# A change to a kernel

A Trainium2 kernel in raw Bass. Each change is traced through the code before it is run; then its result is given, and at the end why.

## The inputs

From the reference program:

~~~python
D_MODEL = 1024
BATCH = 1
SEQ = 1024
DEPTH = 2
GRID_W = 64
Q_BLOCK = 128
HEAD_DIM = 64
N_HEADS_A = 8
N_KV_A = 2
N_HEADS_B = 4
MLA_Q_RANK = 192
MLA_KV_RANK = 128
MLA_NOPE = 64
MLA_ROPE = 32
MLA_V = 64
N_HEADS_C = 4
DIFF_QK = 32
DIFF_V = 64
D_FF = 2816
CONV_W = 3
ROPE_BASE = 10000.0
EPS = 1e-6
A_WIDTH = N_HEADS_A * HEAD_DIM + 2 * N_KV_A * HEAD_DIM
B_WIDTH = MLA_Q_RANK + MLA_KV_RANK + MLA_ROPE
C_WIDTH = 2 * N_HEADS_C * 2 * DIFF_QK + N_HEADS_C * DIFF_V
IN_WIDTH = A_WIDTH + B_WIDTH + C_WIDTH
MIX_WIDTH = N_HEADS_A * HEAD_DIM + N_HEADS_B * MLA_V + N_HEADS_C * DIFF_V
kernel_name = 'hybrid_parallel_heads_encoder'
_drawn_inputs = setup_inputs
def setup_inputs(seed: int = 0) -> dict:
    key = jax.random.key(seed)
    ks = jax.random.split(key, 21)
    def nrm(k, shape, scale):
        return scale * jax.random.normal(k, shape, jnp.float32)
    def gain(k, shape):
        return 1.0 + 0.02 * jax.random.normal(k, shape, jnp.float32)
    L = DEPTH
    return dict(
        x=jax.random.normal(ks[0], (BATCH, SEQ, D_MODEL), jnp.float32),
        norm_attn=gain(ks[1], (L, D_MODEL)),
        w_in=nrm(ks[2], (L, D_MODEL, IN_WIDTH), D_MODEL ** -0.5),
        q_norm_a=gain(ks[3], (L, HEAD_DIM)),
        k_norm_a=gain(ks[4], (L, HEAD_DIM)),
        q_a_norm_b=gain(ks[5], (L, MLA_Q_RANK)),
        w_uq_b=nrm(ks[6], (L, MLA_Q_RANK, N_HEADS_B * (MLA_NOPE + MLA_ROPE)), MLA_Q_RANK ** -0.5),
        kv_a_norm_b=gain(ks[7], (L, MLA_KV_RANK)),
        w_ukv_b=nrm(ks[8], (L, MLA_KV_RANK, N_HEADS_B * (MLA_NOPE + MLA_V)), MLA_KV_RANK ** -0.5),
        lambda_q1_c=nrm(ks[9], (L, DIFF_QK), 0.1),
        lambda_k1_c=nrm(ks[10], (L, DIFF_QK), 0.1),
        lambda_q2_c=nrm(ks[11], (L, DIFF_QK), 0.1),
        lambda_k2_c=nrm(ks[12], (L, DIFF_QK), 0.1),
        subln_c=gain(ks[13], (L, DIFF_V)),
        w_out=nrm(ks[14], (L, MIX_WIDTH, D_MODEL), MIX_WIDTH ** -0.5),
        norm_ffn=gain(ks[15], (L, D_MODEL)),
        w_up=nrm(ks[16], (L, D_MODEL, 2 * D_FF), D_MODEL ** -0.5),
        conv_w=nrm(ks[17], (L, CONV_W, 2 * D_FF), CONV_W ** -0.5),
        conv_b=nrm(ks[18], (L, 2 * D_FF), 0.01),
        w_down=nrm(ks[19], (L, D_FF, D_MODEL), D_FF ** -0.5),
        final_norm=gain(ks[20], (D_MODEL,)),
    )
def setup_inputs(seed=0):
    import zlib
    import numpy as np
    out = dict(_drawn_inputs(seed))
    spreads = {}
    factors = {'norm_attn': 2.745,
     'q_norm_a': 8.0,
     'k_norm_a': 8.0,
     'q_a_norm_b': 8.0,
     'kv_a_norm_b': 8.0,
     'lambda_q1_c': 4.842,
     'lambda_k1_c': 8.0,
     'subln_c': 5.061,
     'norm_ffn': 2.681,
     'conv_b': 5.476,
     'final_norm': 2.952}
    for name, (base, spread) in spreads.items():
        noise = np.random.default_rng([zlib.crc32(name.encode()), seed]).standard_normal(out[name].shape)
        drawn = base * np.exp(spread * noise) if base else spread * noise
        out[name] = __import__('jax').numpy.asarray(drawn.astype(out[name].dtype))
    for name, factor in factors.items():
        out[name] = (out[name] * factor).astype(out[name].dtype)
    return out
~~~

## The kernel

This version passes the check below. Parts that the changes do not touch are left out, as marked.

~~~python
from contextlib import ExitStack
import numpy as np
import concourse.bass as bass
from concourse import mybir
F32 = mybir.dt.float32
F32R = mybir.dt.float32r
F16 = mybir.dt.float16
ALU = mybir.AluOpType
ACT = mybir.ActivationFunctionType
AX = mybir.AxisListType
P = 128
L, T, D = 2, 1024, 1024
KT = D // P
TT = T // P
HALF = 512
HD = 64
NA, NKV, NB, NC = 8, 2, 4, 4
QR, KVR, NOPE, ROPE = 192, 128, 64, 32
CQK = 32
# ... lines 20 to 23 left out
GRID_W = 64
# ... lines 25 to 30 left out
NT = len(TILES)
CQ1 = QR - P
KR0, KR1 = CQ1, CQ1 + ROPE
ITEMS = [0, 1, 2, "uq", "ukv"] + list(range(3, NT))
NI = len(ITEMS)
A_TILES = [t for t in range(NT) if TILES[t][0] in ("aq", "ak")]
C_TILES = [t for t in range(NT) if TILES[t][0] in ("cq_", "ck_")]
JOBS = {0: [("sx", 0)], 2: [("scq", 0)], 3: [("sckv", 0)], 4: [("uq", 0), ("uq", 1), ("uq", 2)], 5: [("sa", 4), ("ukv", 0), ("ukv", 1)],
# ... lines 39 to 43 left out
SQUARED = [0, 1, 2] + A_TILES
OUTS = [1] + A_TILES
EVENTS = {3: [("z", 3)], 4: [("uq", 1), ("uq", 2), ("kr", 1)], 5: [("uq", 0), ("z", 5), ("ukv", 0), ("ukv", 1), ("z", 4)],
# ... lines 47 to 53 left out
SLOT_OF = [n % SLOTS if n < EARLY else n % 2 for n in range(len(EVENT_LIST))]
# ... lines 55 to 90 left out
def build(nc, x_in, first_gain, w_in, w_uq, w_ukv, w_out, w_up, w_down, vecs, consts, dist, rope_a, rope_b, out):
    def dram(name, shape):
        return nc.dram_tensor(name, shape, F32).ap()
    qa_d, ka_d = dram("qa_d", (2, NA * HD, T)), dram("ka_d", (2, NKV * HD, T))
# ... lines 95 to 97 left out
    v_d, vc_d = dram("v_d", (2, T, (NKV + NB) * HD)), dram("vc_d", (T, NC * HD))
    x_d = dram("x_d", (KT, P, T))
    ctx = ExitStack()
    with ctx:
        def sb(stack, name, shape, dt=F32):
            return stack.enter_context(nc.sbuf_tensor(name, shape, dt))
# ... lines 104 to 120 left out
        ch, cl = sb(ph1, "ch", [P, 3, T], F32R), sb(ph1, "cl", [P, 3, T], F32R)
        wqh, wql = sb(ph1, "wqh", [P, 2, 384], F32R), sb(ph1, "wql", [P, 2, 384], F32R)
# ... lines 123 to 139 left out
        nrm, osum = sb(ph2, "nrm", [P, HALF]), sb(ph2, "osum", [P, HALF])
        pth, ptl = sb(ph2, "pth", [P, NPT, HALF], F32R), sb(ph2, "ptl", [P, NPT, HALF], F32R)
# ... lines 142 to 144 left out
        ptf = sb(ph2, "ptf", [P, NPT, HALF])
# ... lines 146 to 155 left out
        ps = ctx.enter_context(nc.psum_tensor("ps", [P, 8, HALF], F32))
# ... lines 157 to 167 left out
        w_hi, w_lo, proj_done, z_ready = sem("w_hi"), sem("w_lo"), sem("proj_done"), sem("z_ready")
# ... lines 169 to 186 left out
            sem(n) for n in ("up_done", "u_ready", "tap_mid", "conv_done", "silu_done", "prod_done", "a_hi", "a_lo"))
        down_done, y_done = sem("down_done"), sem("y_done")
        half_squared, half_added = sem("half_squared"), sem("half_added")
        fin_ready, fin_trans, fin_copied, out_stored = sem("fin_ready"), sem("fin_trans"), sem("fin_copied"), [sem(f"out_stored{i}") for i in range(10)]
        def settle(eng):
            eng.sem_inc(settled[eng.engine.name], 1)
        def meet(eng, l, n):
            settle(eng)
            eng.drain().then_inc(fence, 1)
            eng.wait_ge(fence, l * 5 + 5 * n + 5)
        class Steps:
            def __init__(self, eng, s):
                self.eng, self.s, self.base, self.n = eng, s, 0, 0
            def __call__(self, ins):
                self.n += 1
                ins.then_inc(self.s, 1)
                self.eng.wait_ge(self.s, self.base + self.n)
            def enter(self, i, loop, first=0):
                was = (self.base, self.n)
                self.base, self.n = (i - first) * STEPS[loop] + (self.base + self.n), 0
                return was
            def leave(self, was, loop, passes):
# ... lines 209 to 215 stand in the diff
        RINGS = [ring_dmas(max(n for n in range(len(EVENT_LIST)) if SLOT_OF[n] == p)) for p in range(SLOTS)]
        def event_no(kind, a):
            return EVENT_LIST.index((kind, a))
        def split_no(kind, a):
            return SPLITS.index((kind, a)) + 1
        def ring(kind, a, s):
            slot = SLOT_OF[event_no(kind, a)]
            return rg[:, 2 * slot + s, :] if slot < 2 else xr[:, 2 * (slot - 2) + s, :]
        def out_no(t):
            return OUTS.index(t) + 1
        def job_no(kind, a):
            return JOB_LIST.index((kind, a))
        FREED = [x for x in JOB_LIST if x not in SPLITS or x == ("uq", 0)]
        def free_no(kind, a):
            return FREED.index((kind, a)) + 1
        READY = [x for x in JOB_LIST if x[0] not in ("scq", "sckv", "sa")]
        NR = len(READY)
        def ready_no(kind, a):
            return READY.index((kind, a))
        def item_no(t):
            return ITEMS.index(t)
        stage = [z[:, 0, :], z[:, 1, :], e[:, 0, :], e[:, 1, :], ra[:, 0, :], ra[:, 1, :], rb_[:, 0, :], rb_[:, 1, :]]
# ... lines 238 to 240 left out
        def half(a, j):
            t, b = j % KT, j // KT
            return a[:, t, b * HALF:(b + 1) * HALF]
        def half_square(j):
            if j % KT == 0:
                return rstd[:, j // KT * HALF:(j // KT + 1) * HALF]
            return cv[:, j % 4 // 2, j % 2 * HALF:(j % 2 + 1) * HALF]
        def half_of(a, n):
            return a[:, n * HALF:(n + 1) * HALF]
# ... lines 250 to 317 left out
                step.leave(was, "dve quad", QUADS)
            for q in range(FT - QUAD * (1 + QUADS)):
                fn(1 + QUADS, q)
        def part_rows(x):
            low, high = slice(0, HD), slice(HD, P)
            return (low, high) if x["par"] == 0 else (high, low)
        def mix_at(t_, x):
            p0, c0 = HD * x["par"], x["half"] * HALF
            return t_[p0:p0 + HD, bass.ds(x["tile"], 1), c0:c0 + HALF].rearrange("p a n -> p (a n)")
        block = ctx.enter_context(nc.Block())
        @block.sync
        def _(sp):
            sp.dma_start(cst[:, :], consts).then_inc(const_loaded, 16)
            sp.dma_start(gain0[:, :], first_gain).then_inc(const_loaded, 16)
            for m in range(TT):
                sp.dma_start(stage[m], x_in[m * P:(m + 1) * P, :]).then_inc(x_in_full[m], 16)
            def raw_load(l, n, wait=True):
                row = l
                if wait:
                    sp.wait_ge(w_lo, l * NI + n - 1)
                    settle(sp)
# ... lines 339 to 345 stand in the diff
                    sp.dma_start(w, w_in[bass.ds(row, 1), it, :, :].rearrange("a p n -> p (a n)")).then_inc(full, 16)
            for n in range(4):
                raw_load(0, n, wait=n >= 2)
            meet(sp, 0, 0)
            for l in range(L):
                sp.dma_start(vec[:, :], vecs[bass.ds(l, 1), :, :].rearrange("a p n -> p (a n)")).then_inc(vec_loaded, 16)
                for i in range(2):
                    sp.dma_start(ra[:, i, :], rope_a[i]).then_inc(rope_loaded, 16)
                    sp.dma_start(rb_[:, i, :], rope_b[i]).then_inc(rope_loaded, 16)
                sp.dma_start(x_d.rearrange("k p t -> p k t"), xT[:, :, :]).then_inc(x_stored, 16)
                def store_event(kind, a):
                    n = event_no(kind, a)
                    stored = ring_stored[SLOT_OF[n]]
                    if (kind, a) in WHOLE:
                        sp.wait_ge(job_free, l * len(FREED) + free_no(kind, a))
                        i = [t for t in range(NT) if TILES[t][0] == "vc"].index(a)
                        sp.dma_start(vc_d.rearrange("(m p) c -> p m c", p=P)[:, :, i * P:(i + 1) * P],
                                     ring(kind, a, 0).bitcast(F32).rearrange("p (m c) -> p m c", m=TT)).then_inc(stored, 16)
                        return
                    for s, ready in enumerate((split_hi, split_lo)):
                        sp.wait_ge(ready, l * len(SPLITS) + split_no(kind, a))
# ... lines 367 to 371 left out
                        elif kind == "uq":
# ... lines 373 to 383 left out
                def load_operands(hh):
                    group, h = head(hh)
                    st, full = stack[hh % 2], stack_full[hh % 2]
                    if hh >= 2:
                        sp.wait_ge(scores_done, l * NS + items_before(2 * hh - 2))
                    if group == "A":
                        for s in range(2):
                            sp.dma_start(st[0][s * HD:(s + 1) * HD, :].bitcast(F32), qa_d[s, h * HD:(h + 1) * HD, :]).then_inc(full, 16)
                            for c in range(2):
                                kv = h // (NA // NKV)
                                sp.dma_start(st[1 + s][c * HD:(c + 1) * HD, :].bitcast(F32), ka_d[s, kv * HD:(kv + 1) * HD, :]).then_inc(full, 16)
                    elif group == "B":
                        for s in range(2):
                            sp.dma_start(st[s][0:NOPE, :].bitcast(F32), qn_d[s, h * NOPE:(h + 1) * NOPE, :]).then_inc(full, 16)
                            sp.dma_start(st[s][NOPE:96, :].bitcast(F32), qr_d[s, h * ROPE:(h + 1) * ROPE, :]).then_inc(full, 16)
                            sp.dma_start(st[2 + s][0:NOPE, :].bitcast(F32), kn_d[s, h * NOPE:(h + 1) * NOPE, :]).then_inc(full, 16)
                            sp.dma_start(st[2 + s][NOPE:96, :].bitcast(F32), kr_d[s]).then_inc(full, 16)
                    else:
                        for i in range(2):
                            r0 = (2 * h + i) * CQK
                            for c in range(4):
                                rows = slice(c * CQK, (c + 1) * CQK)
                                sp.dma_start(st[2 * i][rows, :].bitcast(F32), qc_d[c % 2, r0:r0 + CQK, :]).then_inc(full, 16)
                                sp.dma_start(st[2 * i + 1][rows, :].bitcast(F32), kc_d[c // 2, r0:r0 + CQK, :]).then_inc(full, 16)
                def load_values(hh):
                    group, h = head(hh)
                    full = v_full[hh % 2]
                    if hh >= 2:
                        sp.wait_ge(av_done, l * (8 * NU) + 16 * (hh - 1) + AV_CREDIT)
                    if group == "C":
                        sp.dma_start(vfull[hh % 2][:, :, :], vc_d.rearrange("(m p) c -> p m c", p=P)[:, :, h // 2 * P:(h // 2 + 1) * P]).then_inc(full, 16)
                        return
                    c0 = (h // (NA // NKV) if group == "A" else NKV + h) * HD
                    for s in range(2):
                        sp.dma_start(vst[hh % 2][:, :, s * HD:(s + 1) * HD].bitcast(F32),
                                     v_d[s].rearrange("(m p) c -> p m c", p=P)[:, :, c0:c0 + HD]).then_inc(full, 16)
# ... lines 420 to 443 left out
                def load_out(t):
                    if t >= 2:
                        sp.wait_ge(up_lo, l * (KT + FT) + t - 1)
                    sp.dma_start(wslot(wraw, t % 2).rearrange("p (k n) -> p k n", k=KT),
                                 w_out[bass.ds(l, 1), :, t * P:(t + 1) * P].rearrange("a (k p) n -> p (a k) n", p=P)).then_inc(out_full[t % 2], 16)
                sp.wait_ge(w_lo, (l + 1) * NI)
# ... lines 450 to 460 left out
                def load_up(f):
                    sp.wait_ge(up_lo, l * (KT + FT) + KT + f)
                    v3 = wraw[:, :].rearrange("p (k c n) -> p k c n", k=KT, c=2)
                    for c in range(2):
                        sp.dma_start(v3[:, :, c, :], w_up[bass.ds(l, 1), :, bass.ds(f * P + c * FF, P)].rearrange("a (k p) n -> p (a k) n", p=P)).then_inc(up_full, 16)
                def load_down(g):
                    if not (isinstance(g, int) and g == 0):
                        sp.wait_ge(dn_lo, l * GROUPS + g)
                    sp.dma_start(draw[:, :, :], w_down[bass.ds(l, 1), bass.ds(g * (2 * P), 2 * P), :].rearrange("a (c p) n -> p (a c) n", p=P)).then_inc(dn_full, 16)
# ... lines 470 to 488 left out
                    for n in range(4):
                        raw_load(l + 1, n, wait=n >= 2)
                    meet(sp, l, 1)
                    settle(sp)
            for j in range(2 * KT):
                t, b = j % KT, j // KT
                sp.wait_ge(fin_copied, j + 1)
                sp.dma_start(out.rearrange("(m p) d -> p m d", p=P)[:, 4 * b:4 * b + 4, t * P:(t + 1) * P],
                             SCALED[j % len(SCALED)].rearrange("p (m d) -> p m d", m=4)).then_inc(out_stored[j % len(SCALED)], 16)
            for n, s in enumerate(out_stored):
                sp.wait_ge(s, 16 * len(range(n, 2 * KT, len(SCALED))))
        @block.gpsimd
        def _(pool):
            def add_squares(n0, s0, sq_bufs):
                for t in range(1, KT):
                    pool.wait_ge(x_squared, n0 + t + 1)
                    if t > 1:
                        pool.wait_ge(sq_added, s0 + t - 1)
                    pool.tensor_tensor(rstd[:, :], rstd[:, :], sq_bufs[t % len(sq_bufs)], ALU.add).then_inc(sq_added, 1)
            def lo_item(l, n):
                it, w = ITEMS[n], wslot(wraw, n % 2)
# ... lines 510 to 516 stand in the diff
                    pool.tensor_tensor(wslot(w0l, it % 2), w, wslot(w0h, it % 2).bitcast(F32), ALU.subtract).then_inc(w_lo, 1)
            for n in range(2):
                lo_item(0, n)
            pool.sem_inc(sq_added, KT - 1)
            meet(pool, 0, 0)
            for l in range(L):
                for n in range(2, NI):
                    lo_item(l, n)
                def scale_output(x):
                    rows = slice(HD * x["par"], HD * x["par"] + HD)
                    if x["group"] == "C":
                        return
                    pool.wait_ge(o_read, l * NAB + x["ab"] + 1 + O_CREDIT)
                    pool.wait_ge(norm_copied, l * NU + x["u"] + 1 + N_CREDIT)
                    pool.tensor_tensor(osum[rows, :], osum[rows, :], nrm[rows, :], ALU.mult).then_inc(o_ready, 1)
                    pool.wait_ge(o_ready, l * NU + x["u"] + 1 + O_CREDIT)
                def lo_mix(x):
                    rows = slice(HD * x["par"], HD * x["par"] + HD)
                    pool.wait_ge(mix_hi, l * NU + x["u"] + 1)
                    pool.tensor_tensor(mix_at(xgl, x), osum[rows, :], mix_at(xgh, x).bitcast(F32), ALU.subtract).then_inc(mix_lo, 1)
                    pool.wait_ge(mix_lo, l * NU + x["u"] + 1 + MIX_CREDIT)
                def mix_maps(x, q):
# ... lines 539 to 561 left out
                def lo_out(t):
                    pool.wait_ge(up_hi, l * (KT + FT) + t + 1)
                    pool.tensor_tensor(wslot(w0l, t % 2), wslot(wraw, t % 2), wslot(w0h, t % 2).bitcast(F32), ALU.subtract).then_inc(up_lo, 1)
# ... lines 565 to 572 left out
                def lo_up(f, par):
                    pool.wait_ge(up_hi, l * (KT + FT) + KT + f + 1)
                    pool.tensor_tensor(up_weights(par)[1][:, :], wraw[:, :], up_weights(par)[0][:, :].bitcast(F32), ALU.subtract).then_inc(up_lo, 1)
                def lo_down(g):
                    pool.wait_ge(dn_hi, l * GROUPS + g + 1)
                    pool.tensor_tensor(dnl[:, :, :], draw[:, :, :], dnh[:, :, :].bitcast(F32), ALU.subtract).then_inc(dn_lo, 1)
# ... lines 579 to 597 left out
            n = 0
            for j in range(2 * KT):
                if j % KT in (0, KT - 1):
                    continue
                pool.wait_ge(half_squared, j + 1)
                if n:
                    pool.wait_ge(half_added, n)
                pool.tensor_tensor(half_square(j // KT * KT), half_square(j // KT * KT), half_square(j), ALU.add).then_inc(half_added, 1)
                n += 1
        @block.scalar
        def _(act):
            def gained(t, gain, final):
                act.wait_ge(*final)
                act.activation(xgh[:, t, :], xT[:, t, :], ACT.Identity, scale=gain[:, t:t + 1]).then_inc(xg_hi, 1)
            def square(t, final, s0, *bufs):
                act.wait_ge(*final)
                if t > len(bufs):
                    act.wait_ge(sq_added, s0 + t - len(bufs))
                act.activation(rstd[:, :] if t == 0 else bufs[t % len(bufs)], xT[:, t, :], ACT.Square).then_inc(x_squared, 1)
            def hi_item(l, n, wait=True):
                it, w = ITEMS[n], wslot(wraw, n % 2)
# ... lines 619 to 625 stand in the diff
                    if wait:
                        act.wait_ge(proj_done, l * NT + it - 1)
                    act.activation(wslot(w0h, it % 2), w, ACT.Copy).then_inc(w_hi, 1)
            act.wait_ge(const_loaded, 32)
            for t in range(KT):
                if t < KT // 2:
                    act.wait_ge(x_final, t + 1)
                else:
                    act.wait_ge(xt_done, t + 1)
                act.activation(two(xgh[:, t, :]), first_banks(t), ACT.Identity, scale=gain0[:, t:t + 1]).then_inc(xg_hi, 1)
                if t >= KT // 2:
                    act.activation(two(xT[:, t, :]), first_banks(t), ACT.Copy).then_inc(xt_copied, 1)
                if t < 2:
                    hi_item(0, t, wait=False)
            for m in range(TT):
                act.wait_ge(x_in_full[m], 16)
                act.activation(stage[m], stage[m], ACT.Square, accum_out=xsum[:, m:m + 1]).then_inc(x_squared, 1)
            act.wait_ge(x_squared, TT)
            act.activation(xroot[:, :], xsum[:, :], ACT.Sqrt, bias=eps, scale=1.0 / D).then_inc(x_root, 1)
            meet(act, 0, 0)
            for l in range(L):
# ... lines 647 to 655 left out
                def hi_event(kind, a):
                    rows = slice(0, P)
                    if kind == "uq":
                        act.wait_ge(roped, l + 1)
                        src = e[:, 0, :]
                    elif kind == "kr":
                        act.wait_ge(out_ready, l * len(OUTS) + out_no(a))
                        src, rows = e[:, 1, :], slice(KR0, KR1)
# ... lines 664 to 670 left out
                    act.activation(ring(kind, a, 0)[rows, :], src[rows, :], ACT.Copy).then_inc(split_hi, 1)
                def job(kind, a):
# ... lines 673 to 678 left out
                    if kind == "sx" and l == 0:
                        act.activation(two(rstd[:, :]), src, ACT.Copy).then_inc(job_free, 1)
                    elif kind in ("sx", "scq", "sckv", "sa"):
# ... lines 682 to 692 left out
                        root(j, r[:, :], {"sx": 1.0 / D, "scq": 1.0 / QR, "sckv": 1.0 / KVR, "sa": 1.0 / HD}[kind])
                    elif kind == "uq" and a == 0:
                        act.activation(two(e[:, 0, :]), src, ACT.Copy, scale=SCALE_B).then_inc(job_free, 1)
                    elif kind == "uq":
                        ring_free(kind, a)
                        act.activation(two(ring(kind, a, 0)), src, ACT.Copy, scale=SCALE_B).then_inc(split_hi, 1)
                    elif kind == "ukv" and a < 2:
                        ring_free(kind, a)
                        act.activation(two(ring(kind, a, 0)), src, ACT.Copy).then_inc(split_hi, 1)
                    elif kind == "ukv":
                        act.wait_ge(split_lo, l * len(SPLITS) + (split_no("uq", 0) if a == 3 else split_no("kr", 1)))
                        act.activation(two(e[:, 3 - a, :]), src, ACT.Copy).then_inc(job_free, 1)
                    else:
# ... lines 706 to 708 left out
                        if (kind, a) in WHOLE:
                            act.activation(dst.bitcast(F32), s4, ACT.Copy).then_inc(job_free, 1)
                        else:
                            act.activation(dst, s4, ACT.Copy).then_inc(split_hi, 1)
# ... lines 713 to 731 left out
                for t in range(NT):
# ... lines 733 to 735 left out
                    if t == 5:
                        job("sa", 4)
                        hi_event("uq", 0)
# ... lines 739 to 751 left out
                    if t in SQUARED:
                        act.wait_ge(z_ready, l * NT + t + 1)
                        n, rows = SQUARED.index(t), CQ1 if t == 1 else P
                        if n:
                            act.wait_ge(sq_free, l * len(SQUARED) + n)
                        act.activation(sq[0:rows, :], (ckv if t == 2 else z[:, t % 2, :])[0:rows, :], ACT.Square).then_inc(sq_ready, 1)
                    if t - 1 in A_TILES:
                        hi_event("z", t - 1)
                def copy_norm(x):
                    act.wait_ge(norm_done, l * NU + x["u"] + 1)
                    act.wait_ge(o_ready, l * NU + x["u"] + O_CREDIT)
                    act.activation(nrm[:, :], ps[:, 7 - x["half"], :], ACT.Copy).then_inc(norm_copied, 1)
                def copy_part(x):
# ... lines 765 to 769 left out
                    act.activation(osum[there, :], ps[here, 6 + x["half"], :], ACT.Copy).then_inc(part_copied, 1)
                def hi_mix(x):
                    act.wait_ge(o_ready, l * NU + x["u"] + 1 + O_CREDIT)
                    rows = slice(HD * x["par"], HD * x["par"] + HD)
                    act.activation(mix_at(xgh, x), osum[rows, :], ACT.Copy).then_inc(mix_hi, 1)
                def act_unit(x, prev, nx, after):
                    for s in range(8):
# ... lines 777 to 784 left out
                        act.activation((ptf if x["group"] == "C" else pth)[:, s % NPT, :], ps[:, 4 + s % 2, :], ACT.Copy).then_inc(pt_hi, 1)
# ... lines 786 to 796 left out
                        if x["k"] == NU - 1 and s == 5:
                            act.wait_ge(c_stat, l * 2 + 2)
                            act.activation(croot[:, :], ps[:, 2, 0:4 * TT], ACT.Sqrt, bias=eps, scale=1.0 / HD).then_inc(c_root, 1)
                        if x["k"] == NU - 1 and s >= 6:
                            c = s - 6
                            act.wait_ge(c_inverted, l + 1)
                            act.activation(crep[c].rearrange("p (m n) -> p m n", n=HD), cinv[:, 2 * TT * c:2 * TT * (c + 1)].unsqueeze(2).to_broadcast([P, 2 * TT, HD]),
                                           ACT.Copy).then_inc(c_repeated, 1)
                def hi_out(t):
# ... lines 806 to 810 left out
                    act.activation(wslot(w0h, t % 2), wslot(wraw, t % 2), ACT.Copy).then_inc(up_hi, 1)
# ... lines 812 to 816 left out
                for c in range(2):
                    act.wait_ge(c_normed, l * 2 + c + 1)
                    act.activation(xgh[:, 6 + c, :], prob1b[:, c, :], ACT.Copy).then_inc(c_hi, 1)
                hi_mix(last)
                def hi_up(f, par):
# ... lines 822 to 826 left out
                    act.activation(up_weights(par)[0][:, :], wraw[:, :], ACT.Copy).then_inc(up_hi, 1)
                def hi_down(g):
# ... lines 829 to 833 left out
                    act.activation(down_weights(g)[0], draw[:, :, :], ACT.Copy).then_inc(dn_hi, 1)
# ... lines 835 to 850 left out
                def mid_tap(f, c):
# ... lines 852 to 854 left out
                    act.activation(cv[:, c, :], u[:, c, 1:T + 1], ACT.Identity,
                                   scale=vec[:, bass.ds(f + (V_CONV + 2 * FT + c * FT), 1)],
                                   bias=vec[:, bass.ds(f + (V_CONV + 6 * FT + c * FT), 1)]).then_inc(tap_mid, 1)
# ... lines 858 to 860 left out
                def hi_a(m, q):
# ... lines 862 to 864 left out
                    act.activation(ah[:, q, :], cv[:, 0, :], ACT.Copy).then_inc(a_hi, 1)
# ... lines 866 to 905 left out
        def _(dve):
# ... lines 907 to 911 left out
            def lo_gained(t, n, gain):
                dve.wait_ge(xg_hi, n)
                dve.scalar_tensor_tensor(xgl[:, t, :], xT[:, t, :], gain[:, t:t + 1], xgh[:, t, :].bitcast(F32),
                                         ALU.mult, ALU.subtract).then_inc(xg_lo, 1)
# ... lines 916 to 919 left out
            def first_lo(t):
# ... lines 921 to 924 left out
                dve.scalar_tensor_tensor(two(xgl[:, t, :]), first_banks(t), gain0[:, t:t + 1], two(xgh[:, t, :].bitcast(F32)),
                                         ALU.mult, ALU.subtract).then_inc(xg_lo, 1)
# ... lines 927 to 935 left out
            for l in range(L):
                def evacuate(t):
                    dve.wait_ge(proj_done, l * NT + t + 1)
                    zz = ckv if t == 2 else z[:, t % 2, :]
# ... lines 940 to 945 left out
                    if t == 1:
                        dve.tensor_tensor(two(z[0:CQ1, 1, :]), ps[0:CQ1, 2:4, :], two(rstd[0:CQ1, :]), ALU.mult)
                        dve.tensor_tensor(two(e[KR0:KR1, 1, :]), ps[KR0:KR1, 2:4, :], two(rstd[KR0:KR1, :]), ALU.mult).then_inc(z_ready, 1)
                        dve.wait_ge(z_ready, l * NT + t + 1)
                        return
                    for b in range(2):
                        src, dst, rs = ps[:, 2 * (t % 2) + b, :], zz[:, b * HALF:(b + 1) * HALF], rstd[:, b * HALF:(b + 1) * HALF]
                        if TILES[t][0] == "cq_":
                            i = C_TILES.index(t) // 2
                            ins = dve.scalar_tensor_tensor(dst, src, cst[:, C_SC + i:C_SC + i + 1], rs, ALU.mult, ALU.mult)
                        else:
                            ins = dve.tensor_tensor(dst, src, rs, ALU.mult)
                    ins.then_inc(z_ready, 1)
                    dve.wait_ge(z_ready, l * NT + t + 1)
                def rope(v, tab, r0, r1, shift, other):
                    mask = [j // (2 * shift) * 2 * shift + (j + shift) % (2 * shift) for j in range(32)]
                    settle(dve)
                    step(dve.stream_shuffle(other[r0:r1, :], v[r0:r1, :], mask))
                    step(dve.tensor_tensor(other[r0:r1, :], other[r0:r1, :], tab[r0:r1, 1, :], ALU.mult))
                    step(dve.tensor_tensor(v[r0:r1, :], v[r0:r1, :], tab[r0:r1, 0, :], ALU.mult))
                    return dve.tensor_tensor(v[r0:r1, :], v[r0:r1, :], other[r0:r1, :], ALU.add)
                def latent(t, slot, gain, rows):
# ... lines 968 to 974 stand in the diff
                    dve.wait_ge(split_hi, l * len(SPLITS) + split_no(kind, a))
                    hi, lo = ring(kind, a, 0), ring(kind, a, 1)
                    src = None
                    if (kind, a) in JOB_LIST:
                        j = job_no(kind, a)
                        src = ps[:, 4 + 2 * (j % 2):6 + 2 * (j % 2), :]
                    if kind == "uq" and a:
                        ins = dve.scalar_tensor_tensor(two(lo), src, SCALE_B, two(hi.bitcast(F32)), ALU.mult, ALU.subtract)
                    elif kind == "ukv":
                        ins = dve.tensor_tensor(two(lo), src, two(hi.bitcast(F32)), ALU.subtract)
                    elif kind in ("tr", "tv"):
                        ins = dve.tensor_tensor(lo.rearrange("p (m c) -> p m c", m=TT), src.rearrange("p b (m c) -> p (b m) c", m=4),
                                                hi.bitcast(F32).rearrange("p (m c) -> p m c", m=TT), ALU.subtract)
                    else:
                        rows = slice(KR0, KR1) if kind == "kr" else slice(0, P)
                        src = {"uq": e[:, 0, :], "kr": e[:, 1, :]}.get(kind, z[:, a % 2, :])
                        ins = dve.tensor_tensor(lo[rows, :], src[rows, :], hi[rows, :].bitcast(F32), ALU.subtract)
                    ins.then_inc(split_lo, 1)
                def per_head(t):
                    wait_root("sa", t)
                    zz = z[:, t % 2, :]
                    g = V_QG if TILES[t][0] == "aq" else V_KG
                    step(dve.reciprocal(r[:, :], r[:, :]))
                    step(dve.scalar_tensor_tensor(zz, zz, vec[:, g:g + 1], r[:, :], ALU.mult, ALU.mult))
                    rope(zz, ra, 0, P, 16, r).then_inc(out_ready, 1)
# ... lines 1000 to 1040 left out
                lo_event("uq", 1)
                lo_event("uq", 2)
# ... lines 1043 to 1045 left out
                dve.wait_ge(job_free, l * len(FREED) + free_no("uq", 0))
# ... lines 1047 to 1059 left out
                def mix_weight():
                    dve.wait_ge(lam_exp, l + 1)
                    step(dve.tensor_tensor(small[:, 4:5], small[:, 3:4], small[:, 2:3], ALU.subtract))
                    step(dve.tensor_tensor(small[:, 4:5], small[:, 4:5], vec[:, V_LI:V_LI + 1], ALU.subtract))
# ... lines 1064 to 1082 left out
                def sum_output(x):
                    rows, there = slice(HD * x["par"], HD * x["par"] + HD), part_rows(x)[1]
                    if x["group"] == "C":
# ... lines 1086 to 1088 left out
                        dve.tensor_tensor(osum[rows, :], ps[rows, 6 + x["half"], :], nrm[rows, :], ALU.mult).then_inc(o_ready, 1)
                        return
                    dve.wait_ge(part_copied, l * NAB + x["ab"] + 1)
                    dve.tensor_tensor(osum[rows, :], ps[there, 6 + x["half"], :], osum[there, :], ALU.add).then_inc(o_read, 1)
                def dve_unit(x, prev, nx, after):
                    for s in range(8):
# ... lines 1095 to 1103 left out
                        if x["group"] != "C":
                            dve.wait_ge(pt_hi, l * (8 * NU) + x["u"] * 8 + s + 1)
                            dve.tensor_tensor(ptl[:, s % NPT, :], ps[:, 4 + s % 2, :], pth[:, s % NPT, :].bitcast(F32), ALU.subtract).then_inc(pt_lo, 1)
# ... lines 1107 to 1117 left out
                def lo_c(c):
                    dve.wait_ge(c_hi, l * 2 + c + 1)
                    dve.tensor_tensor(xgl[:, 6 + c, :], prob1b[:, c, :], xgh[:, 6 + c, :].bitcast(F32), ALU.subtract).then_inc(c_lo, 1)
# ... lines 1121 to 1130 left out
                for t in range(KT):
# ... lines 1132 to 1134 left out
                    if 2 <= t < 2 + ASIDE:
                        dve.wait_ge(aside_hi, l * ASIDE + t - 1)
                        dve.scalar_tensor_tensor(al[:, QUAD - ASIDE + t - 2, :], xT[:, t - 2, :], vec[:, V_FFN + t - 2:V_FFN + t - 1],
                                                 ah[:, QUAD - ASIDE + t - 2, :].bitcast(F32), ALU.mult, ALU.subtract).then_inc(aside_lo, 1)
                for n, t in enumerate(GAIN_ORDER):
# ... lines 1140 to 1143 left out
                def conv_in(f, c):
                    base = 4 if isinstance(f, int) and f == 1 else 0
                    for b in range(2):
                        dve.wait_ge(up_done, l * (4 * FT) + f * 4 + 2 * c + b + 1)
                        ins = dve.tensor_tensor(u[:, c, 1 + b * HALF:1 + (b + 1) * HALF], ps[:, base + 2 * c + b, :],
                                                rstd[:, b * HALF:(b + 1) * HALF], ALU.mult)
                    ins.then_inc(u_ready, 1)
                    dve.wait_ge(u_ready, l * (2 * FT) + f * 2 + c + 1)
                def tap(f, c, k):
                    return dve.scalar_tensor_tensor(cv[:, c, :], u[:, c, k:k + T], vec[:, bass.ds(f + (V_CONV + 2 * k * FT + c * FT), 1)],
# ... lines 1154 to 1164 left out
                def lo_a(f, q):
                    dve.wait_ge(a_hi, l * FT + f + 1)
                    dve.tensor_tensor(al[:, q, :], cv[:, 0, :], ah[:, q, :].bitcast(F32), ALU.subtract).then_inc(a_lo, 1)
                def lo_up(f, par):
                    dve.wait_ge(up_hi, l * (KT + FT) + KT + f + 1)
                    dve.tensor_tensor(up_weights(par)[1][:, :], wraw[:, :], up_weights(par)[0][:, :].bitcast(F32), ALU.subtract).then_inc(up_lo, 1)
                def lo_down(g):
                    dve.wait_ge(dn_hi, l * GROUPS + g + 1)
                    hi, lo = down_weights(g)
                    dve.tensor_tensor(lo, draw[:, :, :], hi.bitcast(F32), ALU.subtract).then_inc(dn_lo, 1)
                def add_down(g, j):
                    t, b = down_part(l, g, j)
                    dve.wait_ge(down_done, l * (16 * GROUPS) + g * 16 + j + 1)
                    xs = xT[:, t, b * HALF:(b + 1) * HALF]
# ... lines 1179 to 1245 left out
        def _(pe):
# ... lines 1247 to 1262 left out
            def three(outs, wh_, wl_, xh, xl, start, stop):
                for n, (a, x_) in enumerate(((wh_, xh), (wl_, xh), (wh_, xl))):
                    for b in range(2):
                        ins = pe.matmul(outs[b], a, x_[:, b * HALF:(b + 1) * HALF], start=start and n == 0, stop=stop and n == 2)
                return ins
            for l in range(L):
                def project(t):
                    pe.wait_ge(w_lo, l * NI + item_no(t) + 1)
# ... lines 1271 to 1279 left out
                    outs = [ps[:, 2 * (t % 2) + b, :] for b in range(2)]
                    for k in range(KT):
                        if t == 0:
                            pe.wait_ge(xg_lo, l * 16 + k + 1)
                        ins = three(outs, wslot(w0h, t % 2)[:, k * P:(k + 1) * P], wslot(w0l, t % 2)[:, k * P:(k + 1) * P],
                                    xgh[:, k, :], xgl[:, k, :], k == 0, k == KT - 1)
                    ins.then_inc(proj_done, 1)
                def bank(j, b):
                    return ps[:, 4 + 2 * (j % 2) + b, :]
                def squares_sum(j, n, lhsT, src, start, stop):
                    pe.wait_ge(sq_ready, l * len(SQUARED) + n + 1)
                    for b in range(2):
                        ins = pe.matmul(bank(j, b), lhsT, src[:, b * HALF:(b + 1) * HALF], start=start, stop=stop)
                    return ins
                def job(kind, a):
                    j = job_no(kind, a)
                    if j >= 2:
                        if JOB_LIST[j - 2] in FREED:
                            pe.wait_ge(job_free, l * len(FREED) + free_no(*JOB_LIST[j - 2]))
                        else:
                            pe.wait_ge(split_lo, l * len(SPLITS) + split_no(*JOB_LIST[j - 2]))
                    if kind == "sx" and l == 0:
                        pe.wait_ge(xt_copied, KT // 2)
                        pe.wait_ge(x_inverted, 1)
                        for m in range(TT):
                            ins = pe.transpose(ps[:, 4 + m // 4, m % 4 * P:(m % 4 + 1) * P], xinv[:, m:m + 1].to_broadcast([P, P]), ident)
                    elif kind == "sx":
                        pe.wait_ge(sq_added, l * 14 + 7)
                        for b in range(2):
                            ins = pe.matmul(bank(j, b), ones, rstd[:, b * HALF:(b + 1) * HALF], start=True, stop=True)
                    elif kind == "scq":
                        squares_sum(j, 1, ones[0:64, :], sq[0:64, :], False, True).then_inc(sq_free, 1)
                        ins = None
                    elif kind in ("sckv", "sa"):
                        n = 2 if kind == "sckv" else SQUARED.index(a)
                        squares_sum(j, n, ones if kind == "sckv" else blk, sq[:, :], True, True).then_inc(sq_free, 1)
                        ins = None
                    elif kind == "uq":
# ... lines 1318 to 1326 stand in the diff
                            pe.wait_ge(latent_ready, l * 2 + 2)
                        ins = three([bank(j, 0), bank(j, 1)], wkh[:, a * P:(a + 1) * P], wkl[:, a * P:(a + 1) * P],
                                    ch[:, 2, :], cl[:, 2, :], True, True)
                    else:
                        if kind == "tr":
                            pe.wait_ge(job_free, l * len(FREED) + free_no("ukv", 2 + a))
                            src = e[:, 1 - a, :]
                        else:
                            pe.wait_ge(z_ready, l * NT + a + 1)
                            src = z[:, a % 2, :]
                        for m in range(TT):
                            ins = pe.transpose(ps[:, 4 + 2 * (j % 2) + m // 4, (m % 4) * P:(m % 4 + 1) * P], src[:, m * P:(m + 1) * P], ident)
                    if ins is not None:
                        ins.then_inc(job_ready, 1)
                def score_item(x, i):
                    it, st, b = x["item0"] + i, stack[x["par"]], x["half"]
                    if i == 0 and x["half"] == 0:
                        g = x["group"]
                        pe.wait_ge(stack_full[x["par"]], (l * LOADED[0] + LOADED0[g] + LOADS[g] + x["pair"] * LOADS[g]) * 16)
                    if x["k"] == 0 and i < 2:
                        pe.wait_ge(z_ready, l * NT + NT - 1 + i)
                    pe.wait_ge(exp_done, l * NS + it - 1 + EXP_CREDIT)
                    qt = i // 2 if x["group"] == "C" else i
                    c0 = b * HALF + qt * P
                    if x["group"] == "A":
                        rows, terms = P, ((0, 1), (0, 2))
                    elif x["group"] == "B":
                        rows, terms = 96, ((0, 2), (1, 2), (0, 3))
                    else:
                        rows, terms = P, ((2 * (i % 2), 2 * (i % 2) + 1),)
                    for n, (q, k) in enumerate(terms):
                        for kh in range(2):
                            ins = pe.matmul(score_banks(i)[:, kh, :], st[q][0:rows, c0:c0 + P], st[k][0:rows, kh * HALF:(kh + 1) * HALF],
# ... lines 1360 to 1394 left out
                def sum_squares_c(c):
                    pe.wait_ge(c_squared, l * 2 + c + 1)
                    for m in range(TT):
                        o = 2 * (c * TT + m)
                        ins = pe.matmul(ps[:, 2, o:o + 2], prob1b[:, c, m * P:(m + 1) * P], blk[:, 0:P:HD], start=True, stop=True)
# ... lines 1400 to 1446 left out
                def out_tile(t):
                    outs = [ps[:, 2 * (t % 2) + b, :] for b in range(2)]
# ... lines 1449 to 1453 left out
                    for n, k in enumerate(OUT_ORDER):
# ... lines 1455 to 1460 left out
                        ins = three(outs, wslot(w0h, t % 2)[:, k * P:(k + 1) * P], wslot(w0l, t % 2)[:, k * P:(k + 1) * P],
# ... lines 1462 to 1465 left out
                def up(f, par):
# ... lines 1467 to 1469 left out
                    if first and f == 0:
                        for k in range(KT):
# ... lines 1472 to 1477 left out
                            for c in range(2):
# ... lines 1479 to 1481 left out
                                for n, (a, x_) in enumerate(((wh, xh), (wl, xh), (wh, xl))):
                                    for b in range(2):
                                        ins = pe.matmul(ps[:, 2 * c + b, :], a[:, o:o + P], x_[:, b * HALF:(b + 1) * HALF],
# ... lines 1485 to 1491 left out
                    for c in range(2):
# ... lines 1493 to 1499 left out
                        for b in range(2):
                            for k in range(KT):
                                o = (2 * k + c) * P
                                for n, (a, x_) in enumerate(((wh, xgh), (wl, xgh), (wh, xgl))):
                                    ins = pe.matmul(ps[:, base + 2 * c + b, :], a[:, o:o + P], x_[:, k, b * HALF:(b + 1) * HALF],
                                                    start=k == 0 and n == 0, stop=k == KT - 1 and n == 2)
                            ins.then_inc(up_done, 1)
                def down(g, slot, j0, j1):
# ... lines 1508 to 1510 left out
                    for j in range(j0, j1):
# ... lines 1512 to 1514 left out
                        for n in range(6):
                            f, a, x_ = n // 3, (hi, lo, hi)[n % 3], (ah, ah, al)[n % 3]
                            ins = pe.matmul(ps[:, 4 + j % 4, :], a[:, f, t * P:(t + 1) * P], x_[:, slot + f, b * HALF:(b + 1) * HALF],
# ... lines 1518 to 1524 left out
                def stat_half(b):
                    pe.wait_ge(half_added, (KT - 2) * (b + 1))
                    pe.wait_ge(half_squared, KT * (b + 1))
                    for m in range(4):
                        for n, j in enumerate((KT * b, KT * b + KT - 1)):
# ... lines 1530 to 1540 left out
                def pe_step(m, q):
                    f = m * QUAD + q
                    up(f, q % 2)
                    if isinstance(f, int) and f == 0:
                        pe.wait_ge(sq_added, l * 14 + 14)
                        for b in range(2):
                            ins = pe.matmul(ps[:, 6 + b, :], ones, rstd[:, b * HALF:(b + 1) * HALF], start=True, stop=True)
# ... lines 1548 to 1562 left out
def shape_constants():
# ... lines 1564 to 1567 left out
    cst[:, C_BLK:C_BLK + P] = np.kron(np.eye(2), np.ones((HD, HD)))
    for t in range(2):
        for p in range(P):
            cst[p, C_SC + t] = -SCALE_C / SLOPES[2 * t + p // HD]
    cst[:, C_SC + 2:C_SC + 4] = 1.0
    cst[:, C_EPS], cst[:, C_EPS + 1] = EPS, EPS * HD
    j = np.arange(DW)[None, :] - (T - P)
    dist = np.abs(np.arange(P)[:, None] - j).astype(np.float16)
    def rope(dim, copies):
        nf = dim // 4
        inv = (f(10000.0) ** (-np.arange(nf, dtype=f) / f(nf))).astype(f)
        rows, cols = (np.arange(T) // GRID_W).astype(f), (np.arange(T) % GRID_W).astype(f)
        parts_c, parts_s = [], []
        for pos in (rows, cols):
# ... lines 1582 to 1588 left out
    return cst, dist, rope(HD, 2), rope(ROPE, 4), li
def kernel(**inputs):
# ... lines 1591 to 1600 left out
    w_uq = a["w_uq_b"].reshape(L, QR, NB, NOPE + ROPE)
    w_uq = np.concatenate([w_uq[..., NOPE:].reshape(L, QR, NB * ROPE), w_uq[..., :NOPE].reshape(L, QR, NB * NOPE)], axis=-1)
    w_ukv = a["w_ukv_b"].reshape(L, KVR, NB, 2, HD).transpose(0, 1, 3, 2, 4).reshape(L, KVR, 2 * NB * HD)
    norms = list(a["norm_attn"]) + [a["final_norm"]]
    vecs = np.zeros((L, P, VW), f)
    for i in range(L):
# ... lines 1607 to 1612 left out
        v[0:QR - P, V_CQG + 1] = a["q_a_norm_b"][i][P:]
        v[:, V_CKVG] = a["kv_a_norm_b"][i]
        v[:, V_SUB] = np.tile(a["subln_c"][i], 2)
        for n, name in enumerate(("lambda_q1_c", "lambda_k1_c", "lambda_q2_c", "lambda_k2_c")):
# ... lines 1617 to 1621 left out
    arrays = dict(x=a["x"].reshape(T, D), first_gain=columns(norms[0]), w_in=np.ascontiguousarray(w_in), w_uq=np.ascontiguousarray(w_uq), w_ukv=np.ascontiguousarray(w_ukv),
# ... lines 1623 to 1629 left out
~~~

## The check

Each version is built for the chip and then run in the instruction-level simulator with its race detector on. The run must end, and the outputs must be finite and agree with the reference within bounds. A version can fail by a data race, a semaphore race, a deadlock, NaN or inf, wrong values, a read of memory that it has not written, or a refusal by the build. The simulator fills memory that was never written with NaN and refuses most reads of bytes that still belong to an earlier tile.

## Change 1, to the kernel above

~~~diff
--- before.py
+++ after.py
@@ -209,7 +209,7 @@
                 assert self.n == STEPS[loop], f"STEPS {loop} = {self.n}"
                 self.base, self.n = was[0], was[1] + STEPS[loop] * passes
         def raw_dmas(n):
-            return sum(2 if ITEMS[m] == "uq" else 1 for m in range(n % 2, n + 1, 2))
+            return sum(3 if ITEMS[m] == "uq" else 1 for m in range(n % 2, n + 1, 2))
         RAWS = [raw_dmas(NI - 2 + (NI + p) % 2) for p in range(2)]
         def ring_dmas(n):
             return sum(1 if EVENT_LIST[m] in WHOLE else 2 for m in range(n + 1) if SLOT_OF[m] == SLOT_OF[n])
@@ -339,7 +339,8 @@
                 it, w, full = ITEMS[n], wslot(wraw, n % 2), wraw_full[n % 2]
                 if it == "uq":
                     sp.dma_start(w[:, 0:384], w_uq[bass.ds(row, 1), 0:P, :].rearrange("a p n -> p (a n)")).then_inc(full, 16)
-                    sp.dma_start(w[0:QR - P, 384:768], w_uq[bass.ds(row, 1), P:QR, :].rearrange("a p n -> p (a n)")).then_inc(full, 16)
+                    for i in range(2):
+                        sp.dma_start(w[i * HD:(i + 1) * HD, 384:768], w_uq[bass.ds(row, 1), P:QR, :].rearrange("a p n -> p (a n)")).then_inc(full, 16)
                 elif it == "ukv":
                     sp.dma_start(w[:, 0:512], w_ukv[bass.ds(row, 1), :, :].rearrange("a p n -> p (a n)")).then_inc(full, 16)
                 else:
@@ -510,7 +511,8 @@
                 pool.wait_ge(w_hi, l * NI + n + 1)
                 if it == "uq":
                     pool.tensor_tensor(wql[:, 0, :], w[:, 0:384], wqh[:, 0, :].bitcast(F32), ALU.subtract)
-                    pool.tensor_tensor(wql[0:64, 1, :], w[0:64, 384:768], wqh[0:64, 1, :].bitcast(F32), ALU.subtract).then_inc(w_lo, 1)
+                    pool.memset(wql[HD:P, 1, :].bitcast(F32), 0.0)
+                    pool.tensor_tensor(wql[0:HD, 1, :], w[0:HD, 384:768], wqh[0:HD, 1, :].bitcast(F32), ALU.subtract).then_inc(w_lo, 1)
                 elif it == "ukv":
                     pool.tensor_tensor(wkl[:, :], w[:, 0:512], wkh[:, :].bitcast(F32), ALU.subtract).then_inc(w_lo, 1)
                 else:
@@ -619,7 +621,7 @@
                 act.wait_ge(wraw_full[n % 2], (l * RAWS[n % 2] + raw_dmas(n)) * 16)
                 if it == "uq":
                     act.activation(wqh[:, 0, :], w[:, 0:384], ACT.Copy)
-                    act.activation(wqh[0:64, 1, :], w[0:64, 384:768], ACT.Copy).then_inc(w_hi, 1)
+                    act.activation(wqh[:, 1, :], w[:, 384:768], ACT.Copy).then_inc(w_hi, 1)
                 elif it == "ukv":
                     act.activation(wkh[:, :], w[:, 0:512], ACT.Copy).then_inc(w_hi, 1)
                 else:
@@ -968,7 +970,8 @@
                     zz = ckv if t == 2 else z[0:rows, t, :]
                     step(dve.scalar_tensor_tensor(zz, zz, gain, r[0:rows, :], ALU.mult, ALU.mult))
                     step(dve.tensor_copy(ch[0:rows, slot, :], zz))
-                    return dve.tensor_tensor(cl[0:rows, slot, :], zz, ch[0:rows, slot, :].bitcast(F32), ALU.subtract)
+                    low = ch[HD:P, 1, :] if slot == 1 else cl[:, slot, :]
+                    return dve.tensor_tensor(low, zz, ch[0:rows, slot, :].bitcast(F32), ALU.subtract)
                 def wait_root(kind, a=0):
                     dve.wait_ge(job_free, l * len(FREED) + free_no(kind, a))
                 def lo_event(kind, a):
@@ -1318,9 +1321,11 @@
                         if a == 0:
                             pe.wait_ge(w_lo, l * NI + item_no("uq") + 1)
                             pe.wait_ge(latent_ready, l * 2 + 1)
-                        for k, rows in ((0, P), (1, QR - P)):
-                            ins = three([bank(j, 0), bank(j, 1)], wqh[0:rows, k, a * P:(a + 1) * P], wql[0:rows, k, a * P:(a + 1) * P],
-                                        ch[0:rows, k, :], cl[0:rows, k, :], k == 0, k == 1)
+                        outs = [bank(j, 0), bank(j, 1)]
+                        three(outs, wqh[:, 0, a * P:(a + 1) * P], wql[:, 0, a * P:(a + 1) * P], ch[:, 0, :], cl[:, 0, :], True, False)
+                        for n, w in enumerate((wqh, wql)):
+                            for b in range(2):
+                                ins = pe.matmul(outs[b], w[:, 1, a * P:(a + 1) * P], ch[:, 1, b * HALF:(b + 1) * HALF], start=False, stop=n == 1)
                     elif kind == "ukv":
                         if a == 0:
                             pe.wait_ge(w_lo, l * NI + item_no("ukv") + 1)
~~~

### Trace

1. The hunks, in order.
- `raw_dmas`: "uq" counts 3 DMAs instead of 2. This feeds `RAWS` and the waits on `wraw_full`.
- `raw_load`: rows `P:QR` of `w_uq` (64 rows) are loaded twice, into `w[0:64, 384:768]` and `w[64:128, 384:768]`, each adding 16 to `full`.
- `lo_item` (GpSimd): a new `memset` of `wql[64:128, 1, :]` through an F32 view. The subtract on rows 0:64 is unchanged and still carries `w_lo`.
- `hi_item` (ScalarE): the second copy covers 128 partitions, `wqh[:, 1, :]` from `w[:, 384:768]`, and carries `w_hi`.
- `latent` (VectorE): for slot 1 the low part goes to `ch[64:128, 1, :]`; for other slots to `cl[:, slot, :]`.
- `job("uq")` (TensorE): `three` for k = 0 with `stop` False, then four matmuls with 128 contraction rows on `ch[:, 1, :]`, into `bank(j, 0)` and `bank(j, 1)`.

2. The count on `wraw_full`. `ITEMS` is [0, 1, 2, "uq", "ukv", 3, ...], so "uq" is n = 3, slot 1. SP now issues 1 + 2 = 3 DMAs for it. `raw_dmas(3)` sums m = 1, 3: 1 + 3 = 4, and `hi_item` waits for 64 in layer 0. For n = 5 the sum is 5, a wait of 80. `RAWS` comes from the same function, so layer 1 starts at `RAWS[1]` × 16, which includes the extra DMA. Can a later load's increments meet the wait early? `raw_load(l, 5)` first does `sp.wait_ge(w_lo, l * NI + n - 1)`, value 4, the increment of item 3. That comes after `w_hi` of item 3, itself after the wait for 64. Issued and awaited counts agree.

3. The new DMA destination `w[64:128, 384:768]`. The earlier tenant of slot 1 is item 1, read whole by ScalarE and GpSimd. `raw_load(0, 3, wait=True)` waits `w_lo >= 2`, the subtract of item 1, which follows `w_hi >= 2`. The three DMAs write disjoint regions: columns 0:384 on all rows, and columns 384:768 on rows 0:64 and on rows 64:128. Source shape `QR - P` = 64 rows by 384 equals the destination shape. ScalarE's wider read finds every byte written.

4. The arithmetic. Rows 0:64 of `wqh[:, 1]` hold Wh, rows 64:128 hold Wh again. `ch[:, 1]` holds xh on rows 0:64 and xl on rows 64:128. The matmul with `wqh` gives Wh·xh + Wh·xl. `wql[:, 1]` holds Wl over zeros, so the second gives Wl·xh + 0·xl. These are the three terms of `three`. Low element i sits on partition 64 + i, and the duplicate weight row 128 + i sits on partition 64 + i as well. xl is finite, so the zero rows add no NaN.

5. Accumulation flags. `three(..., True, False)` sets `start` only at n == 0, once per bank. Each bank then gets two more from `three` and two new ones without `start`; `stop=n == 1` ends each bank on its fifth matmul. All outputs cover 128 partitions by 512 columns. `ins` is the last matmul (n = 1, b = 1) and takes `job_ready`; the Trainium skill, "PSUM — Partial Sum Buffer", states that matmuls start and complete in program order, so that increment covers both banks.

6. The VectorE subtract for slot 1. Inputs `z[0:64, 1, :]` and `ch[0:64, 1, :]` both start at partition 0, so the rule on two SBUF inputs in different quadrants is not met. The output starts at partition 64 with 64 partitions, a quadrant start. The Trainium skill, "VectorE: DVE Perf Modes", treats an output quadrant that differs from the previous one as a held instruction, and its refusal compares input partitions only. The read of `ch[0:64, 1]` follows `step(dve.tensor_copy(...))`, which waits on its own semaphore. The write to rows 64:128 overlaps no input. For slots 0 and 2, `cl[:, slot, :]` needs `rows` = 128; the calls are left out, and `three` reads `ch[:, 2, :]` and, before the change, `ch[0:P, 0, :]` whole, which fits.

7. Who orders the PE read of `ch[64:128, 1, :]`? The same returned instruction that used to write `cl[0:64, 1, :]` now writes it, so `latent_ready >= l * 2 + 1` covers it as it covered the old target. The layer 1 rewrite stands where the old write to `ch[0:64, 1]` stands. Whether `ch` rows 64:128 share bytes with another name is not printed; its allocation `[P, 3, T]` reserves them.

8. The new `memset` and its reader. The PE reads `wql[:, 1, a * P:(a + 1) * P]` on all 128 partitions after `pe.wait_ge(w_lo, l * NI + item_no("uq") + 1)`, value 4 in layer 0. That increment rides on the third GpSimd instruction, the subtract on rows 0:64. The `memset` has no increment and nothing waits on it. Does the later instruction's completion cover it? The Trainium skill, "GPSIMD Engine Reference", states that an instruction completes only when all eight cores report, that idle cores still send a dummy request, and that each core starts the next instruction after finishing its share of the present one. Cores 4 to 7, which own partitions 64 to 127, therefore report on the subtract only after their share of the `memset`. The page's warning concerns a GpSimd instruction reading what another core wrote; the subtract reads `w` and `wqh`, not `wql`. The first subtract, on `wql[:, 0, :]`, rests on the same increment by the same mechanism.

9. The `memset` against its neighbours. It writes `wql[64:128, 1, :]`; the one before writes `wql[:, 0, :]`, the one after `wql[0:64, 1, :]`. The three regions are disjoint, so no same-engine overwrite arises. In layer 1 it overwrites bytes that the PE read in layer 0. It stands behind `pool.wait_ge(w_hi, l * NI + n + 1)`, value NI + 4, and behind the fence of `meet(..., l, 1)`, printed for SP, whose target of 10 needs all five engines. The two subtracts into `wql` have the same exposure and the same cover.

10. Legality of that `memset`. The operand is SBUF, start partition 64, four-byte elements, aligned. It writes an F32R tile through `.bitcast(F32)`, and a matmul then consumes those bytes as F32R. SP fills `st[...]` and `vst[...]` through such views for matmuls, but those are DMAs. On an engine write of this form the Trainium skill does not say; the value 0.0 has the same bits in either view. This stays an open point for the build, with no printed line that refuses it.

11. The wider ScalarE copy. It writes `wqh[64:128, 1, :]`, read only by the PE, through `w_hi` 4, then the GpSimd wait, then `w_lo` 4. No allocation grows, so no space sum is needed.

12. Weighing. Counts match, the three product terms are kept, and every newly read byte has a writer: the second DMA, the wider copy, the `memset`, the subtract. The riskiest new access is the PE read of the zeroed rows of `wql`, closed by `pe.wait_ge(w_lo, l * NI + item_no("uq") + 1)` on the subtract issued after the `memset`. A refusal of the F32 view or of the shifted output partitions is possible but not shown. The forecast is a pass.

Verdict before the run: it passes the check (chance of passing: 77 in 100).

### Result

The version failed with a data race.

~~~text
RaceCondition: Serialization hazard (Pool instruction with Q7 core 4 writing SBUF partitions 64-79 then Pool instruction with Q7 core 0 writing SBUF partitions 64-79): the earlier instruction is Pool instruction #9 and engine Pool is only synchronized with Pool instructions through #7 when the current instruction issues; two Q7 cores both reading, or both writing, the same 16 SBUF partitions at the same time can corrupt data and hang the Pool engine (seen on trn2 hardware). Make the Pool engine wait for the earlier instruction's completion before it issues the current one.
Earlier instruction:
I-1010 :  PL TensorTensor wait:S[w_hi]>=4 out=[dt.float32r@wql_set:[[768, 128], [1, 384]]] in=[dt.float32@wraw_set+1024:[[2048, 128], [1, 384]], dt.float32@wqh_set:[[768, 128], [1, 384]]] op=AluOpType.subtract 
Current instruction:
I-1011 :  PL Memset out=[dt.float32@wql_set+49536:[[768, 64], [1, 384]]] mode=Const constant=0 
~~~

## Trying a fix

The message pairs Pool #9, I-1010, the subtract into `wql[:, 0, :]`, with I-1011, the new `memset` of `wql[HD:P, 1, :]`. Q7 cores count from the operand's start partition. The subtract starts at 0, so core 4 writes partitions 64-79; the `memset` starts at 64, so core 0 writes them. Core 0 can finish its share of the subtract and enter the `memset` while core 4 still writes. Disjoint columns do not help, and Pool is synchronized only through #7. The added `memset` line set this off. A repair can fill `wql[64:128, 1, :]` from the usual cores, or wait. One subtract over 128 partitions does the former without a new count: rows 64:128 become Wl, adding only the small finite product Wl·xl, which belongs to the exact product.

~~~diff
--- before.py
+++ after.py
@@ -512,6 +512,5 @@
                 if it == "uq":
                     pool.tensor_tensor(wql[:, 0, :], w[:, 0:384], wqh[:, 0, :].bitcast(F32), ALU.subtract)
-                    pool.memset(wql[HD:P, 1, :].bitcast(F32), 0.0)
-                    pool.tensor_tensor(wql[0:HD, 1, :], w[0:HD, 384:768], wqh[0:HD, 1, :].bitcast(F32), ALU.subtract).then_inc(w_lo, 1)
+                    pool.tensor_tensor(wql[:, 1, :], w[:, 384:768], wqh[:, 1, :].bitcast(F32), ALU.subtract).then_inc(w_lo, 1)
                 elif it == "ukv":
                     pool.tensor_tensor(wkl[:, :], w[:, 0:512], wkh[:, :].bitcast(F32), ALU.subtract).then_inc(w_lo, 1)
~~~

Both subtracts now start at partition 0 and cover 128 partitions, so each core stays on its own 16. The second DMA and the wider ScalarE copy have written every newly read byte, and `w_hi` and `w_lo` order them with unchanged counts. The fourth term should bring the sum nearer the exact product. The remaining risk is a hidden fault in the shifted VectorE write to `ch[HD:P, 1, :]` or in left-out lines using those rows; a pass is likely. Chance of passing: 88 in 100.

The patched version passed the check.

The run confirms that with both subtracts starting at partition 0 the race report is gone and the values stay within the bounds; the patched version was not run on a chip. The patch cures the fault and adds no wait. It gives up the zero rows, so the result carries a fourth term, Wl·xl. The doubled load, the wider copy and the shifted `latent` write stay. No other printed place needs mending.

## Why change 1 failed

The rule comes from the message: two different Q7 cores must not both write, or both read, the same 16 SBUF partitions at once, whatever the columns. In a GpSimd compute instruction the cores are counted from the operand's start partition. In the passing kernel the two "uq" subtracts wrote `wql[:, 0, :]` and `wql[0:64, 1, :]`, both from partition 0, so each partition kept its core and no wait was needed between them.

The message reports that such a pair can corrupt data and hang the engine, as seen on trn2; this version was not run on a chip.

The trace in hindsight. Step 9 visited the right pair and closed it with "The three regions are disjoint, so no same-engine overwrite arises." It compared bytes, not the cores that serve the partitions.

Step 8 supplied the assumption: "Cores 4 to 7, which own partitions 64 to 127". That is false for the `memset`, whose operand starts at partition 64. The same step took the warning about reads of what another core wrote for the whole hazard; two cores writing the same partitions is another.

The printed code gave a sign. The GpSimd instructions in `scale_output` and `lo_mix`, whose rows start at `HD * x["par"]`, are each followed by a wait on the semaphore they increment, `o_ready` and `mix_lo`. The `memset` starts at `HD` with no wait between it and the subtract before it.

The counts in steps 2, 3 and 5 recount correctly. The refusal left open in step 10 did not occur, and the shifted output of step 6 stands in the patched version.

To carry over. When a change adds a GpSimd instruction with a different start partition from its neighbours, compare the partitions that they write or read, not only the bytes. If they share partitions, look for a wait on the earlier instruction's completion between them.
